# A change to a kernel

A Trainium2 kernel in raw Bass. Each change is traced through the code before it is run; then its result is given, and at the end why.

## The inputs

From the reference program:

~~~python
D_MODEL = 1024
BATCH = 1
SEQ = 512
DEPTH = 2
HEAD_DIM = 64
N_HEADS = D_MODEL // HEAD_DIM
ATTN_DIM = N_HEADS * HEAD_DIM
D_FF = 256 * ((8 * D_MODEL // 3 + 255) // 256)
ROPE_THETA = 10000.0
RMS_EPS = 1e-6
N_A_LAYERS = DEPTH // 2
N_B_LAYERS = DEPTH - N_A_LAYERS
MOBA_BLOCK = 256
MOBA_TOPK = 3
MOBA_Q_CHUNK = 16
DILATED_BRANCHES = ((128, 1), (512, 4), (2048, 16))
N_BRANCHES = len(DILATED_BRANCHES)
N_SUBLAYERS = 3
kernel_name = "yoco_moba_longnet_macaron_adaln"
_drawn_inputs = setup_inputs
def setup_inputs(seed: int = 0) -> dict:
    key = jax.random.key(seed)
    ks = jax.random.split(key, 17)
    D, F = D_MODEL, D_FF
    def w(k, shape, fan_in, gain=1.0):
        return jax.random.normal(k, shape, jnp.float32) * (gain * fan_in ** -0.5)
    def norm_gain(k, shape):
        return 1.0 + 0.05 * jax.random.normal(k, shape, jnp.float32)
    return {
        "x": jax.random.normal(ks[0], (BATCH, SEQ, D), jnp.float32),
        "c": jax.random.normal(ks[1], (BATCH, D), jnp.float32),
        "ada_w": w(ks[2], (DEPTH, D, N_SUBLAYERS * 3 * D), D, 0.5),
        "ada_b": 0.02 * jax.random.normal(ks[3], (DEPTH, N_SUBLAYERS * 3 * D), jnp.float32),
        "norm_g": norm_gain(ks[4], (DEPTH, N_SUBLAYERS, D)),
        "ffn_w_gate": w(ks[5], (DEPTH, 2, D, F), D),
        "ffn_w_up": w(ks[6], (DEPTH, 2, D, F), D),
        "ffn_w_down": w(ks[7], (DEPTH, 2, F, D), F),
        "moba_w_qkv": w(ks[8], (N_A_LAYERS, D, 3 * ATTN_DIM), D),
        "moba_w_o": w(ks[9], (N_A_LAYERS, ATTN_DIM, D), ATTN_DIM),
        "kv_ada_w": w(ks[10], (D, 2 * D), D, 0.5),
        "kv_ada_b": 0.02 * jax.random.normal(ks[11], (2 * D,), jnp.float32),
        "kv_norm_g": norm_gain(ks[12], (D,)),
        "kv_w": w(ks[13], (D, N_BRANCHES * 2 * ATTN_DIM), D),
        "dil_w_q": w(ks[14], (N_B_LAYERS, D, N_BRANCHES * ATTN_DIM), D),
        "dil_w_o": w(ks[15], (N_B_LAYERS, ATTN_DIM, D), ATTN_DIM),
        "final_g": norm_gain(ks[16], (D,)),
    }
def setup_inputs(seed=0):
    import zlib
    import numpy as np
    out = dict(_drawn_inputs(seed))
    spreads = {}
    factors = {'ada_b': 2.789, 'norm_g': 3.48, 'kv_ada_b': 8.0, 'kv_norm_g': 8.0}
    for name, (base, spread) in spreads.items():
        noise = np.random.default_rng([zlib.crc32(name.encode()), seed]).standard_normal(out[name].shape)
        drawn = base * np.exp(spread * noise) if base else spread * noise
        out[name] = __import__('jax').numpy.asarray(drawn.astype(out[name].dtype))
    for name, factor in factors.items():
        out[name] = (out[name] * factor).astype(out[name].dtype)
    return out
~~~

## The kernel

This version passes the check below. Parts that the changes do not touch are left out, as marked.

~~~python
from contextlib import ExitStack
import numpy as np
import concourse.bass as bass
from concourse import mybir
F32 = mybir.dt.float32
F32R = mybir.dt.float32r
BF16 = mybir.dt.bfloat16
ALU = mybir.AluOpType
ACT = mybir.ActivationFunctionType
P = 128
D = 1024
S = 512
# ... lines 13 to 16 left out
KT = D // P
FT = F // P
TT = S // P
G = HEADS // 4
HALF = HD // 2
NB = 3
# ... lines 23 to 30 left out
PHASES = (("ffn0", FFN_UNITS), ("mixA", 24), ("woA", 10), ("ffn1", FFN_UNITS), ("kv", 48),
          ("ffn2", FFN_UNITS), ("mixB", 24), ("woB", 10), ("ffn3", FFN_UNITS))
UNIT0, PAIR0 = {}, {}
_u = _p = 0
for _name, _n in PHASES:
    UNIT0[_name], PAIR0[_name] = _u, _p
    _u += _n
    _p += FT + 4 if _name[:3] == "ffn" else 0 if _name[:2] == "wo" else _n // 2
# ... lines 39 to 62 left out
FIRST_PRE = {"A": 8, "B": 10}
FIRST_SUBSTEPS = {"A": {0: (8,), 1: (9,)} | {step: SUBSTEPS[step] for step in range(2, 14)},
# ... lines 65 to 71 left out
X_FIRST = {"ffn0": 0, "woA": 4, "ffn1": 12, "ffn2": 16, "woB": 20, "ffn3": 28}
OUT_K = 6
OUT_N = OUT_K * P
OUT_PARTS = [(tile, (2 * j, 2 * j + 1)) for tile in range(2, KT) for j in range(OUT_K // 2)]
# ... lines 76 to 83 left out
OUT_BY_POOL = 5
OUT_IN_AHEAD = {"mixA": {10: (0,), 11: (1,), 12: (2,), 13: (3,), 14: (4,)}, "mixB": {11: (0, 1), 12: (2, 3), 13: (4,)}}
TAIL_BANK = {"woA": (0, 1, 2, 3, 4, 6, 5, 0), "woB": (0, 1, 2, 4, 5, 6, 7, 0)}
# ... lines 87 to 93 left out
ROT_LATE = (0, None, 1)
def build(nc, x_t, c_col, ada_first, ada, ada_bias, gains, gate_up, down, mixa_w, kv_w, mixb_w, cos_t, sin_t,
          mask_a, mask_b, ident_in, out):
    with ExitStack() as ctx:
        def sem(name):
            return ctx.enter_context(nc.semaphore(name))
        def sb(stack, name, shape, dt=F32):
            return stack.enter_context(nc.sbuf_tensor(name, shape, dt))
        x = sb(ctx, "x", [P, KT, S])
        h_hi = sb(ctx, "h_hi", [P, KT, S], F32R)
# ... lines 104 to 160 left out
        ps = ctx.enter_context(nc.psum_tensor("ps", [P, 8, 512], F32))
        flat = ps[:].rearrange("p b n -> p (b n)")
        rb = ps[:, 4, :]
        stat = ps[:, 5, 0:TT]
        shift_ps = ps[:, 5, 8:12]
        first_ps = [ps[:, (6, 7, 5)[k % 3], 0:2] for k in range(KT)]
# ... lines 167 to 169 left out
        O_BANK = {"A": 5, "B": 3}
        OT_BANK = {"A": 7, "B": 3}
# ... lines 172 to 174 left out
        dram_q = {"A": scratch("qa", (G, 1, 2, 2, P, S)), "B": scratch("qb", (G, NB, 2, 2, P, S))}
        dram_k = {"A": scratch("ka", (G, 1, 2, 2, P, S)), "B": scratch("kb", (G, NB, 2, 2, P, S))}
        dram_v = {"A": scratch("va", (G, 1, 4, P, TT * 2 * HD)), "B": scratch("vb", (G, NB, 4, P, TT * 2 * HD))}
# ... lines 178 to 202 left out
        xar_done, h_hi_done, h_lo_done = sem("xar_done"), sem("h_hi_done"), sem("h_lo_done")
        rope_done = sem("rope_done")
        q_stored, k_stored, v_stored = sem("q_stored"), sem("k_stored"), sem("v_stored")
        q_direct = sem("q_direct")
        q_landed, k_landed, v_landed = sem("q_landed"), sem("k_landed"), sem("v_landed")
# ... lines 208 to 210 left out
        s_done, negmax_done, exp_done = sem("s_done"), sem("negmax_done"), sem("exp_done")
# ... lines 212 to 214 left out
        ot_done = sem("ot_done")
        att_done = sem("att_done")
        out_in_low = sem("out_in_low")
        h_read = sem("h_read")
# ... lines 219 to 224 left out
        def classes(ap):
            return ap.rearrange("p (c l) -> p c l", c=4)
        def by_class(ap):
            return ap.rearrange("p (l c) -> p c l", c=4)
        def h_count(name):
            order = ("ffn0", "mixA", "woA", "ffn1", "kv", "ffn2", "mixB", "woB", "ffn3")
            return KT * order.index(name)
# ... lines 232 to 238 left out
        def w_dma(sp, u, slot, src, first=False):
# ... lines 240 to 243 left out
        def w_split_hi(act, u, slot, n=UNIT, first=False):
# ... lines 245 to 247 left out
            nc.scalar.copy(w_hi[:, slot, 0:n], w_raw[:, slot, 0:n]).then_inc(w_hi_done, 1)
# ... lines 249 to 256 left out
        def pe_k_tile(bank, slot, k4, in_hi, in_lo, k, last_k):
            for j in range(2):
                cols = slice(k4 * PAIR + j * P, k4 * PAIR + (j + 1) * P)
                mm = three_passes(ps[:, bank + j, :], w_hi[:, slot, cols], w_lo[:, slot, cols],
                                  in_hi[:, k, :], in_lo[:, k, :], k == 0, k == last_k)
            return mm
        def pe_k_tile_v(bank, slot, k4, k, last_k, in_hi=h_hi, in_lo=h_lo):
            cols = slice(k4 * PAIR, (k4 + 1) * PAIR)
            for t in range(TT):
                o = ps[:, bank + t // 2, (t % 2) * PAIR:(t % 2 + 1) * PAIR]
# ... lines 267 to 271 left out
        def pe_keep_busy(n, bank=0):
            for _ in range(n):
                nc.tensor.matmul(ps[:, bank, :], idle[:, 0:P], idle[:], start=True, stop=True)
# ... lines 275 to 300 left out
        def pe_first_pairs(pe):
            for k in range(KT):
# ... lines 303 to 308 left out
                for pair in range(2):
                    for half in range(2):
                        c = (2 * pair + k % 2) * PAIR + half * P
                        mm = three_passes(ps[:, 2 * pair + half, :], w_hi[:, j % 2, c:c + P],
                                          w_lo[:, j % 2, c:c + P], h_hi[:, k, :], h_lo[:, k, :],
# ... lines 314 to 338 left out
        def pe_late_pair(pe, name):
# ... lines 340 to 344 left out
            def rows(ks, halves=(0, 1)):
                for k in ks:
                    pe.wait_ge(late_lo_done, KT * e + k + 1)
                    for j in halves:
                        mm = three_passes(ps[:, j, :], weights(w_hi, k, j), weights(w_lo, k, j),
                                          h_hi[:, k, :], h_lo[:, k, :], k == 0, k == KT - 1)
# ... lines 351 to 401 left out
        def pe_pair(pe, u0, pair, bank, ks, in_hi, in_lo, k_ready=None, between=None):
# ... lines 403 to 415 left out
        def pe_ffn(pe, f):
            name = f"ffn{f}"
            u0, p0, h0 = UNIT0[name], PAIR0[name], h_count(name)
# ... lines 419 to 421 left out
            def body(i, block=None):
                for b in range(2):
                    between = (lambda: pe_ada_sum(pe, block)) if block is not None and b == 0 else None
                    pair = p0 + b - 2 if f == 2 and isinstance(i, int) and i == 0 else i * 2 + p0 + b
                    pe_pair(pe, i * 4 + u0 + 2 * b, pair, 2 * b, FULL_KS, h_hi, h_lo,
# ... lines 427 to 430 left out
            elif f == 0:
# ... lines 432 to 457 left out
        def pe_out_part(pe, name, part):
            tile, ks = part
            if ks[0] == 0:
                out_unit_ready(pe, name, tile)
                if tile < 3:
                    pe.wait_ge(pair_free, PAIR0[name] + (1 if tile < (2 if name == "woA" else 1) else 2))
                else:
                    pe.wait_ge(part_added, (0 if name == "woA" else KT) + tile - 2)
            for k in ks:
                if tile == 0 and k < OUT_BY_POOL:
                    pe.wait_ge(out_in_low, (0 if name == "woA" else OUT_BY_POOL) + k + 1)
                elif tile == 0:
                    pe.wait_ge(h_lo_done, h_count(name) + k + 1)
                cols = slice(k * P, (k + 1) * P)
                mm = three_passes(ps[:, tile % 3, :], w_hi[:, tile % 2, cols], w_lo[:, tile % 2, cols],
                                  h_hi[:, k, :], h_lo[:, k, :], k == 0, k == OUT_K - 1)
            if ks[-1] == OUT_K - 1:
                mm.then_inc(unit_used, 1)
        def pe_out_tail(pe, name, tile, k):
            slot, c = tile // 4, (tile % 4 * 2 + k - OUT_K) * P
            if k == OUT_K:
                if tile % 4 == 0:
                    out_unit_ready(pe, name, 8 + slot)
                if tile == 0:
                    pe.wait_ge(h_lo_done, h_count(name) + OUT_K + 1)
                scored = G * STEPS * (1 if name == "woA" else 2)
                if tile < 3:
                    pe.wait_ge(part_added, (0 if name == "woA" else KT) + (7, 8, 6)[tile])
                elif tile == KT - 1:
                    pe.wait_ge(x_first, X_FIRST[name] + 1)
                elif TAIL_BANK[name][tile] in (6, 7):
                    pe.wait_ge(pt_lo_done, scored)
                elif name == "woB" or tile == 4:
                    pe.wait_ge(negmax_done, scored)
                elif tile == 6:
                    pe.wait_ge(o_done, scored)
            elif tile == 0:
                pe.wait_ge(h_lo_done, h_count(name) + KT)
            mm = three_passes(ps[:, TAIL_BANK[name][tile], :], w_hi[:, slot, c:c + P], w_lo[:, slot, c:c + P],
                              h_hi[:, k, :], h_lo[:, k, :], k == OUT_K, k == KT - 1)
            if k == KT - 1:
                mm.then_inc(unit_used if tile % 4 == 3 else tile_done, 1)
        def pe_kv(pe):
            u0, p0, h0 = UNIT0["kv"], PAIR0["kv"], h_count("kv")
            def h_ready(pe, k):
                pe.wait_ge(h_lo_done, h0 + k + 1)
            def values(i):
                for j in range(4):
# ... lines 506 to 510 left out
                    for k in (2 * j, 2 * j + 1):
                        cols = slice(k % 2 * 2 * PAIR, (k % 2 + 1) * 2 * PAIR)
                        for t in range(TT):
                            tokens = slice(t * P, (t + 1) * P)
                            mm = three_passes(ps[:, V_BANK + t, :], kv_h_hi[:, k, tokens], kv_h_lo[:, k, tokens],
# ... lines 516 to 526 left out
        def pe_mixer(pe, name):
            layer = name[-1]
            is_a = layer == "A"
            nb = 1 if is_a else NB
            u0, p0, h0 = UNIT0[name], PAIR0[name], h_count(name)
# ... lines 532 to 534 left out
            def substep(g, n):
                pair, k = n // KT, n % KT
                unit = n // 4
                first = isinstance(g, int) and g == 0
                second = isinstance(g, int) and g == 1 and n < KT
# ... lines 540 to 542 left out
                if is_a:
# ... lines 544 to 550 left out
                    else:
                        mm = pe_k_tile(bank, unit % 2, k % 4, h_hi, h_lo, k, KT - 1)
                else:
# ... lines 554 to 559 left out
                    for j in range(2):
# ... lines 561 to 564 left out
                        mm = three_passes(ps[:, FIRST_BANKS[unit] if first else unit % 3, :], w_hi[:, unit % 2, cols],
                                          w_lo[:, unit % 2, cols], h_hi[:, kt, :], h_lo[:, kt, :],
# ... lines 567 to 569 left out
                elif n > 20 - 1 and not is_a and isinstance(g, int) and g == G - 1:
                    mm.then_inc(h_read, 1)
            def score(a, s):
                sl, i = (s // 4) % 2, s % 4
                if i == 0:
                    pe.wait_ge(k_landed, a * 512 + 128 * (hd0 + s // 4) + 128)
# ... lines 576 to 603 left out
            def weigh_v(a, s):
                sl, o_ps = (s // 4) % 2, ps[:, O_BANK[layer], 0:2 * HD]
# ... lines 606 to 620 left out
            def transpose_o(a, hp):
                pe.wait_ge(o_done, a * STEPS + st0 + (9 if hp == 0 else 16))
                pe.wait_ge(att_done, a * 2 + 2 * (st0 // STEPS) + hp + 1)
                for t in range(TT):
                    mm = nc.tensor.transpose(ps[:, OT_BANK[layer], t * P:(t + 1) * P],
                                             o_rows[:, t, hp * P:(hp + 1) * P], ident[:])
                mm.then_inc(ot_done, 1)
            def group(g, a, following):
# ... lines 629 to 637 left out
                wo = "wo" + layer
                def early(n):
                    if following is not None:
                        substep(following, n)
                    else:
                        pe_out_part(pe, wo, OUT_AHEAD[n])
# ... lines 644 to 649 left out
                for s in range(STEPS):
# ... lines 651 to 654 left out
                    if s == 15:
                        early(0)
# ... lines 657 to 664 left out
                early(1)
                transpose_p(a, 15)
                weigh_v(a, 14)
                early(2)
                weigh_v(a, 15)
                early(3)
                transpose_o(a, 1)
                if following is None:
                    early(4)
# ... lines 674 to 676 left out
            wo, a = "wo" + layer, G - 1
            for s in range(STEPS):
# ... lines 679 to 682 left out
                for part in subs[:1]:
                    pe_out_part(pe, wo, part)
                if s == 15:
                    pe_out_tail(pe, wo, 0, OUT_K)
                if s >= 1:
                    transpose_p(a, s - 1)
                for part in subs[1:]:
                    pe_out_part(pe, wo, part)
                if s == 15:
                    pe_out_tail(pe, wo, 2, OUT_K)
                if s >= 2:
                    weigh_v(a, s - 2)
            pe_out_tail(pe, wo, 3, OUT_K)
            transpose_p(a, 15)
            weigh_v(a, 14)
            pe_out_tail(pe, wo, 1, OUT_K)
            weigh_v(a, 15)
            pe_out_tail(pe, wo, 4, OUT_K)
            transpose_o(a, 1)
            for tile in (5, 6):
                pe_out_tail(pe, wo, tile, OUT_K)
            for tile in range(KT - 1):
                pe_out_tail(pe, wo, tile, KT - 1)
            for k in (OUT_K, KT - 1):
                pe_out_tail(pe, wo, KT - 1, k)
        def ada_dma(sp, block, k, first=False):
# ... lines 709 to 758 left out
        def mod_store(dve, block):
# ... lines 760 to 763 left out
            at = slice(block, block + 1) if isinstance(block, int) else bass.ds(block, 1)
# ... lines 765 to 793 left out
        def late_high(act, name, n, col_n):
            act.wait_ge(col_ready, col_n)
            nc.scalar.activation(h_hi[:, n, :], x[:, n, :], ACT.Copy, scale=a_col[:, n:n + 1]).then_inc(late_hi_done, 1)
        def late_low(dve, name, n):
            dve.wait_ge(late_hi_done, KT * LATE.index(name) + n + 1)
            nc.vector.scalar_tensor_tensor(out=h_lo[:, n, :], in0=x[:, n, :], scalar=a_col[:, n:n + 1],
                                           in1=h_hi[:, n, :].bitcast(F32), op0=ALU.mult,
# ... lines 801 to 805 left out
        def late_scale(dve, name):
# ... lines 807 to 812 left out
            view = by_class if name == "mixA" else classes
            for j in range(2):
                nc.vector.tensor_tensor(view(scaled[:, j, :]), classes(ps[:, j, :]), classes(factor),
# ... lines 816 to 829 left out
        def dve_norm(dve, name, r, block, gain_row, col_n):
            h0, view = h_count(name), by_class if name == "mixA" else classes
            to_hi, to_lo = (kv_h_hi, kv_h_lo) if name == "kv" else (h_hi, h_lo)
# ... lines 833 to 840 left out
            def low(k):
                dve.wait_ge(h_hi_done, h0 + k + 1)
                nc.vector.scalar_tensor_tensor(out=view(to_lo[:, k, :]), in0=classes(tmp[:, 3 + k % 2, :]),
# ... lines 844 to 860 left out
        def dve_first(dve):
# ... lines 862 to 868 left out
            def low(k):
                dve.wait_ge(h_hi_done, k + 1)
                nc.vector.scalar_tensor_tensor(out=h_lo[:, k, :], in0=tmp[:, 3 + k % 2, :],
                                               scalar=mod[:, 0, k:k + 1], in1=h_hi[:, k, :].bitcast(F32),
# ... lines 873 to 904 left out
            for b in range(2):
                dve.wait_ge(silu_done, b + 1)
                nc.vector.tensor_tensor(prod[:, b, :], ps[:, 2 * b + 1, :], silu_g[:, b, :],
# ... lines 908 to 915 left out
        def act_first(act):
# ... lines 917 to 925 left out
            for k in range(KT):
                act.wait_ge(xar_done, k + 1)
                nc.scalar.activation(h_hi[:, k, :], tmp[:, 3 + k % 2, :], ACT.Identity,
                                     bias=mod[:, 0, k:k + 1]).then_inc(h_hi_done, 1)
# ... lines 930 to 933 left out
            nc.scalar.activation(silu_g[:, 0, :], ps[:, 0, :], ACT.Silu).then_inc(silu_done, 1)
            act.wait_ge(unit_used, 4)
            nc.scalar.activation(silu_g[:, 1, :], ps[:, 2, :], ACT.Silu).then_inc(silu_done, 1)
            w_split_hi(act, 5, 1)
            for b in range(2):
                act.wait_ge(pair_free, b + 3)
                nc.scalar.copy(act_hi[:, b:b + 1, :], prod[:, b:b + 1, :]).then_inc(act_hi_done, 1)
# ... lines 941 to 949 left out
        def next_rows(dve, block, rows):
            h0 = h_count("ffn2")
            def low(k):
                dve.wait_ge(h_hi_done, h0 + k + 1)
                nc.vector.scalar_tensor_tensor(out=h_lo[:, k, :], in0=next_tmp[:, k % 2, :],
                                               scalar=mod[:, block, k:k + 1], in1=h_hi[:, k, :].bitcast(F32),
# ... lines 956 to 965 left out
        def next_high(act, block, rows):
            x0 = KT * NORMS.index("ffn2")
            for k in rows:
                act.wait_ge(xar_done, x0 + k + 1)
                nc.scalar.activation(h_hi[:, k, :], next_tmp[:, k % 2, :], ACT.Identity,
                                     bias=mod[:, block, k:k + 1]).then_inc(h_hi_done, 1)
        def act_norm(act, name, block):
            x0, view = KT * NORMS.index(name), by_class if name == "mixA" else classes
            to_hi = kv_h_hi if name == "kv" else h_hi
            for k in range(KT):
# ... lines 976 to 978 left out
                nc.scalar.activation(view(to_hi[:, k, :]), classes(tmp[:, 3 + k % 2, :]), ACT.Identity,
                                     bias=mod[:, block, k:k + 1]).then_inc(h_hi_done, 1)
# ... lines 981 to 983 left out
            if name in LATE:
                act.wait_ge(xar_done, x0 + KT)
                nc.scalar.copy(late_views(name)[0], rb).then_inc(rb_kept_done, 1)
# ... lines 987 to 1020 left out
        def dve_residual(dve, name, u0, p0, ks, r, res, block, factor, col_n, ada_block=None, late=None):
# ... lines 1022 to 1028 left out
            def body(i, last):
                for b in range(2):
# ... lines 1031 to 1038 left out
                    for j in range(2):
                        n = i * 4 + 2 * b + j
                        nc.vector.scalar_tensor_tensor(
                            out=x[:, bass.ds(n, 1), :], in0=ps[:, 2 * b + j:2 * b + j + 1, :],
# ... lines 1043 to 1057 left out
        def act_ffn(act, f, r_next, late=None):
            name = f"ffn{f}"
            u0, p0 = UNIT0[name], PAIR0[name]
            def body(i, last=False):
                for b in range(2):
# ... lines 1063 to 1065 left out
                    nc.scalar.activation(silu_g[:, b, :], ps[:, 2 * b, :], ACT.Silu).then_inc(silu_done, 1)
# ... lines 1067 to 1069 left out
                    t = slice(t, t + 1) if isinstance(t, int) else bass.ds(t, 1)
                    nc.scalar.copy(act_hi[:, t, :], prod[:, b:b + 1, :]).then_inc(act_hi_done, 1)
# ... lines 1072 to 1079 left out
        def dve_ffn(dve, f, r_next, block, col_n, late=None):
# ... lines 1081 to 1083 left out
            def space_free():
                dve.wait_ge(k_stored, 16 * (4 if f == 1 else 16))
                dve.wait_ge(v_stored, 16 * (4 if f == 1 else 16))
                dve.wait_ge(q_stored, 16 * (16 if f == 3 else 4))
            if f == 3:
                space_free()
            def body(i, q0=None, block=None, summed=None):
                for b in range(2):
                    u, p, t = i * 4 + u0 + 2 * b, i * 2 + p0 + b, i * 2 + b
                    w_split_lo(dve, u + 2, 0)
                    if f in (1, 2) and isinstance(i, int) and 2 * i + b == 2 * f - 2:
# ... lines 1095 to 1101 left out
                    nc.vector.tensor_tensor(prod[:, b, :], ps[:, 2 * b + 1, :], silu_g[:, b, :],
# ... lines 1103 to 1105 left out
                    at = slice(t, t + 1) if isinstance(t, int) else bass.ds(t, 1)
# ... lines 1107 to 1115 left out
            elif f == 0:
# ... lines 1117 to 1131 left out
        def sp_ffn(sp, f):
# ... lines 1133 to 1148 left out
            elif f == 0:
# ... lines 1150 to 1189 left out
        def rope_multiply(dve, x1, x2, rope_n, halves=(0, 1), early=False):
# ... lines 1191 to 1193 left out
            for half in halves:
                for n in (2 * half, 2 * half + 1):
                    src, table = factors[n]
                    op = nc.vector.tensor_tensor(tmp[:, n, :], ps[:, src, :], table[:], ALU.mult)
                if half == 0 and early:
# ... lines 1199 to 1201 left out
        def rope_add(pool, pair, n, late=None, half_n=None):
            if late is not None:
                pool.wait_ge(late_rope, 2 * LATE.index(late) + 1)
            elif half_n is not None:
# ... lines 1206 to 1213 left out
            elif half_n is not None:
# ... lines 1215 to 1217 left out
        def rot_high(act, n, busy, busy_n, late=None):
            if busy is None:
                for half in range(2):
                    act.wait_ge(rope_done, n * 2 + half + 1)
                    op = nc.scalar.copy(rot_buffer(late)[:, 0, half, :], rotated[:, half, :])
# ... lines 1223 to 1226 left out
            nc.scalar.copy(rot_buffer(late)[:, 0], rotated[:]).then_inc(rot_hi_done, 1)
# ... lines 1228 to 1232 left out
        def rot_store(pool, n, dst, dst_sem, late=None):
            st = rot_buffer(late)
            pool.wait_ge(rot_lo_done, n + 1)
            pool.sem_inc(carrier, 1)
            pool.dma_start(dst.rearrange("a h p t -> p a h t"), st.bitcast(F32)).then_inc(dst_sem, 16)
        def v_part(half, part):
            return v_out[:, :, 2 * half:2 * half + 2, part, :].rearrange("p j t d -> p t j d")
        def v_ps(bank, half):
            return ps[:, bank + half, :].rearrange("p (t j d) -> p t j d", t=2, j=4)
        def v_high(act, bank, n, used):
            act.wait_ge(unit_used, used)
            act.wait_ge(v_stored, n * 16)
            for half in range(2):
                nc.scalar.copy(v_part(half, 0), v_ps(bank, half)).then_inc(v_hi_done, 1)
# ... lines 1247 to 1253 left out
        def v_store(pool, pair, dst):
            pool.wait_ge(pair_free, pair + 3)
            pool.sem_inc(carrier, 1)
            pool.dma_start(dst.rearrange("j p n -> p j n"),
# ... lines 1258 to 1262 left out
        def v_both_ps(q, half):
            return ps[:, V_BANK + 2 * half:V_BANK + 2 * half + 2, q * PAIR:(q + 1) * PAIR].rearrange(
                "p t (j d) -> p t j d", j=4)
        def act_kv(act, block):
            u0, n0 = UNIT0["kv"], rope_before("kv") // 2
            def body(i, first=False):
                if first:
                    w_split_hi(act, i * 8 + u0 + 5, 1)
                    rot_high(act, n0, k_stored, 64)
                for j in range(6 if first else 2, 10):
                    w_split_hi(act, i * 8 + u0 + j, j % 2)
                    if j in (4, 6):
                        n = j // 2 - 2
                        rot_high(act, i * 2 + n + n0, k_stored, i * 32 + 16 * n + 64)
                act.wait_ge(unit_used, i * 8 + u0 + 8)
                act.wait_ge(v_stored, i * 32 + 64)
                for half in range(2):
                    for q in range(2):
                        nc.scalar.copy(v_both_part(q, half, 0), v_both_ps(q, half)).then_inc(v_hi_done, 1)
# ... lines 1282 to 1324 left out
        def pool_kv(pool):
            p0 = PAIR0["kv"]
            def body(i, first=False):
                for q in range(2):
                    n = i * 2 + q + rope_before("kv") // 2
                    rope_add(pool, i * 4 + p0 + q, n, "kv" if first and q == 0 else None)
                    rot_store(pool, n, dram_k["B"].rearrange("g b a h p t -> (g b) a h p t")
                              .rearrange("(n q) a h p t -> n q a h p t", q=2)[i, q], k_stored)
# ... lines 1333 to 1364 left out
        def load_rows(sp, tile, dram, a, j, copy, part, landed, n_b=None):
            n_b = dram.shape[1] if n_b is None else n_b
            for half in range(2):
                row = 64 * copy + 32 * half
# ... lines 1369 to 1371 left out
        def head_free(sp, layer, a, j, done):
            if layer == "A" and isinstance(a, int) and a == 0 and j == 0:
                return
            if layer == "B" and isinstance(a, int) and a == 0 and j == 1:
                sp.wait_ge(done, 4 * HEADS)
                return
            sp.wait_ge(done, (a * 4 + (0 if layer == "A" else HEADS) + j - 1) * 4 + 1)
        def load_k(sp, layer, a, j):
            if j == 0:
                sp.wait_ge(k_stored, (a + 1) * 16 if layer == "A" else 16 * 16)
            head_free(sp, layer, a, j, s_done)
            for copy in range(2):
                load_rows(sp, k_hi, dram_k[layer], a, j, copy, 0, k_landed)
                load_rows(sp, k_lo, dram_k[layer], a, j, copy, 1, k_landed)
        def load_v(sp, layer, a, j):
            if j == 0:
                sp.wait_ge(v_stored, (a + 1) * 16 if layer == "A" else 16 * 16)
            head_free(sp, layer, a, j, pv_done)
            nb = 1 if layer == "A" else NB
            sp.dma_start(v_st[:, j % 2, 0:nb].rearrange("p b t a d -> p b (t a d)").bitcast(F32),
                         dram_v[layer][a, :, j].rearrange("b p n -> p b n")).then_inc(v_landed, 16)
        def q_rows(sp, src, n, b, landed):
            sp.wait_ge(rot_lo_done, n + 1)
            for part in range(2):
                for half in range(2):
                    row = 64 * part + 32 * half
                    sp.dma_start(q_st[row:row + 32, 0, b, :].bitcast(F32),
                                 src[0:32, part, half, :].bitcast(F32)).then_inc(landed, 16)
        def load_q(sp, layer, a, j):
            first = isinstance(a, int) and a == 0 and j == 0
            if layer == "A" and first:
                q_rows(sp, rot_st, rope_before("mixA") // 2 + 1, 0, q_landed)
                return
            if layer == "B" and j == 0:
                direct = (1, 2) if first else (2,)
                sp.wait_ge(q_stored, a * 48 + 64 + 48 - 16 * len(direct))
                head_free(sp, layer, a, j, s_done)
                for part in range(2):
                    load_rows(sp, q_st, dram_q[layer], a, j, part, part, q_landed, 3 - len(direct))
                for b in direct:
                    q_rows(sp, rot_buffer(ROT_LATE[b] if first else None),
                           a * 3 + rope_before("mixB") // 2 + b, b, q_direct)
                return
            if j == 0:
                sp.wait_ge(q_stored, (a + 1) * 16)
            elif j == 1 and layer == "B":
                sp.wait_ge(q_stored, a * 48 + 64 + 48)
            head_free(sp, layer, a, j, s_done)
            for part in range(2):
                load_rows(sp, q_st, dram_q[layer], a, j, part, part, q_landed)
        def mixer_bases(name):
            is_a = name[-1] == "A"
            return is_a, 1 if is_a else NB, 0 if is_a else HEADS, 0 if is_a else STEPS * G
        def sp_mixer(sp, name, weights):
            layer, u0 = name[-1], UNIT0[name]
            for j in range(3):
                w_dma(sp, u0 + j, j % 2, weights[j])
            load_tables(sp, name)
            w_dma(sp, u0 + 3, 1, weights[3])
            def group(g, a, gemm, attend):
                def unit(j):
                    if gemm:
                        w_dma(sp, g * 6 + u0 + j, j % 2, weights[g * 6 + j])
                early = not attend and layer == "B"
                loaded = layer == "B" and isinstance(a, int) and a == 0
                if early:
                    load_k(sp, layer, g, 0)
                    load_v(sp, layer, g, 0)
                unit(4)
                for j in range(3):
                    if early and j == 1:
                        load_k(sp, layer, g, 1)
                    if early and j == 2:
                        load_v(sp, layer, g, 1)
                    if attend and not (loaded and j == 0):
                        load_k(sp, layer, a, j + 1)
                    if j == 0:
                        unit(5)
                    if attend:
                        load_q(sp, layer, a, j + 1)
                    if attend and not (loaded and j == 0):
                        load_v(sp, layer, a, j + 1)
                    unit(6 + j)
                if gemm and layer == "A":
                    load_q(sp, layer, g, 0)
                    load_k(sp, layer, g, 0)
                    unit(9)
                    load_v(sp, layer, g, 0)
                elif gemm:
                    if not early:
                        load_k(sp, layer, g, 0)
                        load_v(sp, layer, g, 0)
                    unit(9)
                    load_q(sp, layer, g, 0)
            group(0, None, True, False)
            group(1, 0, True, True)
            with sp.Fori(2, G) as g:
                group(g, g - 1, True, True)
            a = G - 1
            for j, after_q, after_v in ((0, (), (28, 29)), (1, (30,), (31,)), (2, (32,), (33,))):
                load_k(sp, layer, a, j + 1)
                load_q(sp, layer, a, j + 1)
                for n in after_q:
                    w_dma(sp, u0 + n, n % 2, weights[n])
                load_v(sp, layer, a, j + 1)
                for n in after_v:
                    w_dma(sp, u0 + n, n % 2, weights[n])
        def act_mixer(act, name):
            is_a, nb, hd0, st0 = mixer_bases(name)
            u0 = UNIT0[name]
            rope0 = rope_before(name) // 2
            def rot(g, pair):
                first = isinstance(g, int) and g == 0
                if first and pair < 2 or first and not is_a:
                    rot_high(act, rope0 + pair, None, 0, ROT_LATE[pair])
                    return
                if is_a and isinstance(g, int) and g == 1 and pair == 0:
                    act.wait_ge(q_landed, 64)
                    rot_high(act, g * 2, q_stored, 16)
                    return
                if is_a:
                    n, busy, busy_n = g * 2 + pair, (k_stored, q_stored)[pair], g * 16 + 16 * pair
                else:
                    n, busy, busy_n = g * 3 + rope0 + pair, q_stored, g * 48 + 64 + 16 * pair
                    if pair == 0 and not (isinstance(g, int) and g == 0):
# ... lines 1497 to 1504 left out
            def round_pt(a, s):
                w = (s % 4 + 1 if is_a else 6) * P
                act.wait_ge(t_done, a * STEPS + st0 + s + 1)
                nc.scalar.copy(pt_hi[:, s % 2, 0:w], pt_ps[:, 0:w]).then_inc(pt_hi_done, 1)
            def att_copy(a, hp):
                act.wait_ge(ot_done, a * 2 + 2 * (st0 // STEPS) + hp + 1)
                bank, n = OT_BANK[name[-1]], a * 2 + hp
                n = slice(n, n + 1) if isinstance(n, int) else bass.ds(n, 1)
                nc.scalar.copy(att[:, n, :], ps[:, bank:bank + 1, :]).then_inc(att_done, 1)
            def group(g, a, gemm, attend, early):
                def split(j):
                    if gemm:
                        out = isinstance(g, int) and g * 6 + j >= 6 * G
                        w_split_hi(act, g * 6 + u0 + j, j % 2, OUT_N if out else UNIT)
                if not attend:
                    split(5)
                    rot(g, 0)
                    split(6)
                    rot(g, 1)
                    split(7)
                    if is_a:
                        v_high(act, mixa_bank(g, 2), g, g * 6 + u0 + 6)
                        split(8)
                    else:
                        split(8)
                        rot(g, 2)
                    return
                for s in range(STEPS):
                    if s == (12 if is_a else 11):
                        att_copy(a, 0)
                    if s >= 1:
                        round_pt(a, s - 1)
                    exp(a, s)
                    if s in SPLIT_HI:
                        split(SPLIT_HI[s])
                    if gemm and s in ROT_HI[name]:
                        rot(g, ROT_HI[name][s])
                    if gemm and is_a and s == 14:
                        v_high(act, mixa_bank(g, 2), g, g * 6 + u0 + 6)
                    if not early:
                        for k in OUT_IN_AHEAD[name].get(s, ()):
                            act_out_in(act, "wo" + name[-1], k)
# ... lines 1547 to 1555 stand in the diff
            wo, a = "wo" + name[-1], G - 1
            for s in range(STEPS):
                if s == (12 if is_a else 11):
                    att_copy(a, 0)
                if s >= 1:
                    round_pt(a, s - 1)
                exp(a, s)
                for k in OUT_IN.get(s, ()):
                    act_out_in(act, wo, k)
# ... lines 1565 to 1571 stand in the diff
            if name == "woA" and k in (0, 4):
                act.wait_ge(unit_used, UNIT0[name] - (1 if k == 0 else 0))
            elif k < OUT_BY_POOL and k % 2 == 0 and name == "woB":
                act.wait_ge(h_read, k // 2 + 1)
            if k >= OUT_K - 2:
                act.wait_ge(att_done, (0 if name == "woA" else KT) + k + 2)
# ... lines 1578 to 1588 stand in the diff
            act.wait_ge(stat_done, r)
            act.wait_ge(rope_done, 16 if name == "woA" else 64)
            for n in range(KT):
                act.wait_ge(x_first, X_FIRST[name] + n + 1)
                if n >= 3:
                    act.wait_ge(sum_done, n - 2 + 9 * (r - 1))
                nc.scalar.activation(tmp[:, n % 2 if n else 2, :], x[:, n, :], ACT.Square).then_inc(sq_done, 1)
                if n == 3:
                    w_split_hi(act, u0 + 10, 0)
            w_split_hi(act, u0 + 11, 1)
        def pool_out_in(pool, name, k):
            pool.wait_ge(h_hi_done, h_count(name) + k + 1)
            nc.gpsimd.tensor_tensor(classes(h_lo[:, k, :]), out_view(name)(att[:, k, :]),
                                    classes(h_hi[:, k, :].bitcast(F32)),
                                    ALU.subtract).then_inc(out_in_low, 1)
        def dve_out_in(dve, name, k, src=None):
            dve.wait_ge(h_hi_done, h_count(name) + k + 1)
            src = att[:, k, :] if src is None else src
            nc.vector.tensor_tensor(classes(h_lo[:, k, :]), out_view(name)(src),
                                    classes(h_hi[:, k, :].bitcast(F32)),
                                    ALU.subtract).then_inc(h_lo_done, k + 1 if k == OUT_BY_POOL else 1)
        def dve_out_low(dve, name, n):
            w_split_lo(dve, UNIT0[name] + n, n % 2, OUT_N if n < 8 else UNIT)
        def dve_out_add(dve, name, n):
            dve.wait_ge(unit_used, UNIT0[name] + n + 1)
            nc.vector.scalar_tensor_tensor(out=x[:, n, :], in0=ps[:, n % 3, :], scalar=g_col[:, n:n + 1],
                                           in1=x[:, n, :], op0=ALU.mult, op1=ALU.add).then_inc(part_added, 1)
        def dve_out_tail(dve, name, r):
            u0 = UNIT0[name]
            dve_out_in(dve, name, KT - 1, ps[:, OT_BANK[name[-1]], :])
            def add_square(n):
                dve.wait_ge(sq_done, n + 8 * r + 1)
# ... lines 1621 to 1623 left out
            for n in range(KT):
                if n % 4 == 3:
                    dve.wait_ge(unit_used, u0 + 9 + n // 4)
                else:
                    dve.wait_ge(tile_done, (0 if name == "woA" else 6) + n - n // 4 + 1)
                if n == 0:
                    dve.wait_ge(part_added, KT if name == "woA" else 2 * KT)
                nc.vector.scalar_tensor_tensor(out=x[:, n, :], in0=ps[:, TAIL_BANK[name][n], :],
# ... lines 1632 to 1638 left out
        def dve_mixer(dve, name, g_block, col_n, stored):
# ... lines 1640 to 1652 left out
            def o_scale(a, s):
# ... lines 1654 to 1658 left out
                parts = ps[:, O_BANK[name[-1]], 0:2 * HD].rearrange("p (h d) -> p d h", h=2)
                o_sum = ps[:, O_BANK[name[-1]], (2 + s % 2) * HD:(3 + s % 2) * HD]
# ... lines 1661 to 1671 left out
            def read_out(g, pair, half):
# ... lines 1673 to 1675 left out
                elif is_a:
                    bank = mixa_bank(g, pair)
                    rope_multiply(dve, bank, bank + 1, g * 4 + rope0 + 2 * pair, (half,),
                                  isinstance(g, int) and g == 0)
                else:
                    banks = 2 * pair % 3, (2 * pair + 1) % 3
                    if isinstance(g, int) and g == 0:
                        banks = FIRST_BANKS[2 * pair:2 * pair + 2]
                    rope_multiply(dve, *banks, g * 6 + rope0 + 2 * pair, (half,), isinstance(g, int) and g == 0)
            def rot_n(g, pair):
                return g * (2 if is_a else 3) + rope0 // 2 + pair
            def group(g, a, gemm, attend, early):
                def split(j):
                    if gemm:
                        out = isinstance(g, int) and g * 6 + j >= 6 * G
                        w_split_lo(dve, g * 6 + u0 + j, j % 2, OUT_N if out else UNIT)
                if not attend:
                    for pair in range(3):
                        if pair == 0:
# ... lines 1695 to 1700 left out
                            mod_store(dve, stored)
                            split(5)
                            rot_low(dve, rot_n(g, 0), ROT_LATE[0])
# ... lines 1704 to 1713 left out
                            split(8)
                        if pair == 1 or not is_a:
                            rot_low(dve, rot_n(g, pair), ROT_LATE[pair])
                    return
                first = isinstance(g, int) and g == 1
                if first:
                    read_out(g, 0, 0)
                    read_out(g, 0, 1)
                for s in range(STEPS):
                    negated_max(a, s)
                    if s in SPLIT_LO:
                        split(SPLIT_LO[s])
                    halves = READ_OUT[name].get(s, ()) if gemm and not (first and s <= 2) else ()
                    for pair, half in halves[:1]:
                        read_out(g, pair, half)
                    if s >= 1:
                        split_pt(a, s - 1)
                    for pair, half in halves[1:]:
                        read_out(g, pair, half)
                    if s >= 2:
                        o_scale(a, s - 2)
                    if gemm and s in ROT_LO[name]:
                        rot_low(dve, rot_n(g, ROT_LO[name][s]))
                split_pt(a, 15)
                o_scale(a, 14)
                o_scale(a, 15)
                if early:
                    split(8)
            group(0, None, True, False, True)
            groups(dve, is_a, lambda g: group(g, g - 1, True, True, True))
            group(G - 1, G - 2, True, True, False)
            wo, a = "wo" + name[-1], G - 1
# ... lines 1746 to 1754 stand in the diff
                    split_pt(a, s - 1)
                for k in OUT_IN.get(s, ()):
                    dve_out_in(dve, wo, k)
                if s >= 2:
                    o_scale(a, s - 2)
                if s in OUT_ADD:
                    dve_out_add(dve, wo, OUT_ADD[s])
            dve_out_add(dve, wo, 7)
            split_pt(a, 15)
            o_scale(a, 14)
            o_scale(a, 15)
        def pool_mixer(pool, name):
            layer = name[-1]
            is_a, nb, hd0, st0 = mixer_bases(name)
            p0, rope0 = PAIR0[name], rope_before(name)
            def group(g, last=False):
                for pair in range(3):
                    p = g * 3 + p0 + pair
                    if is_a and pair == 2:
# ... lines 1774 to 1779 stand in the diff
                        out_low()
                    first = isinstance(g, int) and g == 0
                    rope_add(pool, p, n, name if pair == 0 and first else None,
                             (1 if is_a else 1 + pair) if pair > 0 and first else None)
                    if not is_a:
                        if pair == 2:
                            pool.wait_ge(q_direct, g * 64 + 128)
                        if pair == 1 and first:
                            pool.wait_ge(q_stored, 64 + 16)
# ... lines 1789 to 1796 stand in the diff
                        rot_store(pool, n, dram_k["A"][g, 0], k_stored)
            def out_low():
                for k in range(OUT_BY_POOL):
                    pool_out_in(pool, "wo" + layer, k)
            group(0)
            with pool.Fori(1, G - 1) as g:
                group(g)
            group(G - 1, True)
            w_split_lo(pool, UNIT0["wo" + layer] + 9, 1)
        block = ctx.enter_context(nc.Block())
        @block.sync
        def _(sp):
            sp.dma_start(c_in[:], c_col).then_inc(c_landed, 16)
            for n in range(X_PARTS):
                part = slice(n * KT // X_PARTS, (n + 1) * KT // X_PARTS)
                sp.dma_start(x[:, part, :], x_t[:, part, :]).then_inc(x_in[n], 16)
            first_w_dma(sp, 0)
            sp.dma_start(mod_bias[:], ada_bias).then_inc(consts_in, 16)
            sp.dma_start(gain[:], gains).then_inc(consts_in, 16)
            sp.dma_start(ident[:], ident_in).then_inc(consts_in, 16)
            for n, v in enumerate(FIRST_ORDER):
                first_dma(sp, v)
                if n in (3, 8, 12):
                    first_w_dma(sp, {3: 1, 8: 2, 12: 3}[n])
            sp_ffn(sp, 0)
            sp_mixer(sp, "mixA", mixa_w)
            sp_ffn(sp, 1)
            sp_kv(sp)
            sp_ffn(sp, 2)
            sp_mixer(sp, "mixB", mixb_w)
            sp_ffn(sp, 3)
            for k in range(KT):
# ... lines 1829 to 1832 left out
        def _(act):
# ... lines 1834 to 1843 left out
            act_out_tail(act, "woA", 2)
# ... lines 1845 to 1858 left out
            act_out_tail(act, "woB", 5)
# ... lines 1860 to 1864 left out
        def _(dve):
# ... lines 1866 to 1878 left out
            dve_out_tail(dve, "woA", 2)
# ... lines 1880 to 1893 left out
            dve_out_tail(dve, "woB", 5)
# ... lines 1895 to 1978 left out
    order = class_order()
# ... lines 1980 to 2036 left out
~~~

## The check

Each version is built for the chip and then run in the instruction-level simulator with its race detector on. The run must end, and the outputs must be finite and agree with the reference within bounds. A version can fail by a data race, a semaphore race, a deadlock, NaN or inf, wrong values, a read of memory that it has not written, or a refusal by the build. The simulator fills memory that was never written with NaN and refuses most reads of bytes that still belong to an earlier tile.

## Change 1, to the kernel above

~~~diff
--- before.py
+++ after.py
@@ -1547,9 +1547,9 @@
                 round_pt(a, 15)
                 if early:
                     split(8)
-                att_copy(a, 1)
-                if not early:
-                    act_out_in(act, "wo" + name[-1], OUT_BY_POOL)
+                    att_copy(a, 1)
+                else:
+                    act_out_bank(act, "wo" + name[-1], OUT_BY_POOL)
             group(0, None, True, False, True)
             groups(act, is_a, lambda g: group(g, g - 1, True, True, True))
             group(G - 1, G - 2, True, True, False)
@@ -1565,7 +1565,7 @@
                 if s in OUT_HIGH:
                     act_out_high(act, wo, OUT_HIGH[s])
             round_pt(a, 15)
-            act_out_last(act, wo)
+            act_out_bank(act, wo, KT - 1)
         def out_view(name):
             return by_class if name == "woA" else classes
         def act_out_in(act, name, k):
@@ -1578,11 +1578,13 @@
             nc.scalar.copy(classes(h_hi[:, k, :]), out_view(name)(att[:, k, :])).then_inc(h_hi_done, 1)
         def act_out_high(act, name, n):
             w_split_hi(act, UNIT0[name] + n, n % 2, OUT_N if n < 8 else UNIT)
-        def act_out_last(act, name):
-            act.wait_ge(ot_done, KT if name == "woA" else 2 * KT)
-            nc.scalar.copy(classes(h_hi[:, KT - 1, :]),
+        def act_out_bank(act, name, k):
+            if name == "woB" and k < OUT_K and k % 2 == 0:
+                act.wait_ge(h_read, k // 2 + 1)
+            act.wait_ge(ot_done, k + (1 if name == "woA" else KT + 1))
+            nc.scalar.copy(classes(h_hi[:, k, :]),
                            out_view(name)(ps[:, OT_BANK[name[-1]], :])).then_inc(h_hi_done, 1)
-            act.wait_ge(h_hi_done, h_count(name) + KT)
+            act.wait_ge(h_hi_done, h_count(name) + k + 1)
             act.sem_inc(att_done, 1)
         def act_out_tail(act, name, r):
             u0 = UNIT0[name]
@@ -1746,9 +1748,10 @@
             dve.wait_ge(mod_ready, g_block + 1)
             nc.vector.tensor_scalar(g_col[:], mod[:, g_block, :], 1.0, None, ALU.mult).then_inc(col_ready, 1)
             dve.wait_ge(col_ready, col_n)
-            dve_out_in(dve, wo, OUT_BY_POOL)
             for s in range(STEPS):
                 negated_max(a, s)
+                if s == 0:
+                    dve_out_in(dve, wo, OUT_BY_POOL, ps[:, OT_BANK[name[-1]], :])
                 if s in OUT_LOW:
                     dve_out_low(dve, wo, OUT_LOW[s])
                 if s >= 1:
@@ -1774,6 +1777,9 @@
                         if last:
                             out_low()
                         v_store(pool, p, dram_v["A"][g, 0])
+                        if isinstance(g, int) and g == 0:
+                            pool.wait_ge(k_landed, 128)
+                            rot_store(pool, n, dram_q["A"][g, 0], q_stored)
                         continue
                     n = g * (2 if is_a else 3) + rope0 // 2 + pair
                     if last and pair == 2:
@@ -1789,8 +1795,8 @@
                         rot_store(pool, n, dram_q["B"][g, pair], q_stored,
                                   ROT_LATE[pair] if isinstance(g, int) and g == 0 else None)
                     elif isinstance(g, int) and g == 0:
-                        dst, stored = ((dram_k, k_stored), (dram_q, q_stored))[pair]
-                        rot_store(pool, n, dst["A"][g, 0], stored, ROT_LATE[pair])
+                        if pair == 0:
+                            rot_store(pool, n, dram_k["A"][g, 0], k_stored, ROT_LATE[pair])
                     elif pair == 0:
                         rot_store(pool, n, dram_q["A"][g, 0], q_stored)
                     else:
~~~

### Trace

1. The diff, hunk by hunk.
 - ACT `group`: with `early` false, `att_copy(a, 1)` and `act_out_in(.., 5)` become `act_out_bank(.., 5)`. It touches `att[:, 5]`, `h_hi[:, 5]`, the OT bank (7 for A, 3 for B), `ot_done`, `att_done` and `h_hi_done`.
 - ACT end of mixer: `act_out_last` becomes `act_out_bank(.., KT - 1)`.
 - Definition: `act_out_bank` takes k, with an `h_read` wait for even k below 6 in woB.
 - DVE: `dve_out_in(.., 5)` moves behind `negated_max(a, 0)` and reads the OT bank instead of `att`.
 - Pool, mixA group 0, pair 2: after `v_store` it adds a wait `k_landed >= 128` and the Q `rot_store` to `dram_q["A"][0, 0]`.
 - Pool, mixA group 0, pair 1: the Q store is removed there.

2. Counts in `act_out_bank`. G is 4, so a = G-2 = 2. The old `att_copy(2, 1)` waited `ot_done >= 2*2+0+1+1 = 6` for A and `4+8+2 = 14` for B. The new wait is `5+1 = 6` and `5+9 = 14`. For k = 7 it is 8 and 16, as in the old `KT` and `2 * KT`. `h_hi_done` reaches h_count+6 with k = 5, since `OUT_IN_AHEAD` gives k = 0..4 earlier on ACT. The counts agree.

3. `att_done`. The sixth copy used to increment it once, and now `act.sem_inc(att_done, 1)` does. That is a sequencer increment, which does not itself await the datapath, but `act.wait_ge(h_hi_done, h_count(name) + k + 1)` stands before it. The total is unchanged, so `act_out_in` for k = 6, waiting `0+6+2 = 8`, still follows `att_copy(3, 0)`. In the printed lines `att[:, 5]` has no remaining reader, because both `out_in` uses now take the bank.

4. Reuse of `h_hi[:, 5]`. For woA, k = 4 already waited `unit_used`. For woB, k = 4 already waited `h_read >= 3`. ACT is strict FIFO, so k = 5 stands behind both. No wait was lost here.

5. Can ACT and DVE collide on the OT bank? The Trainium skill's PSUM page says even two reads of one bank and quadrant by different engines collide. `dve.wait_ge(h_hi_done, h_count(name) + k + 1)` places the DVE read after ACT's copy. DVE reads one PSUM tensor and one SBUF tensor, which is legal, and it is the form `dve_out_tail` already uses.

6. Can PE overwrite the bank before DVE reads it? `att_done` no longer covers the DVE read. In A, the next printed writer of bank 7 is `transpose_o(3, 0)`, waiting `o_done >= 3*16+9 = 57`. That count rests on the scaling of step 8, many DVE instructions after s = 0; the increment inside `o_scale` is left out. In B, bank 3 also holds `O_BANK`, so `weigh_v(3, 0)` at s = 2 is the next writer. It needs the step-0 probabilities from `split_pt(a, 0)`, issued on DVE at s = 1, after `dve_out_in` at s = 0. The exact wait is left out, yet the data flow is there.

7. Does the moved `dve_out_in` deadlock? DVE now does `negated_max(3, 0)` first, which needs `score(3, 0)` from PE. PE must not wait for `h_lo_done >= h_count+6` before that score. Tile 0, k = 5 is the waiting part, and its place depends on `OUT_AHEAD`, whose lines are left out. If `early(4)` held it, PE and DVE would block each other. Nothing printed puts it there, and this stays open.

8. The Pool move: variable and buffer. At pair 2, `n` keeps pair 1's value, `0*2 + rope0//2 + 1`, which is Q's rotation. `ROT_LATE[1]` is None, and the new call defaults to None, so `rot_st` is stored in both. ACT's next overwrite of `rot_st`, `rot(1, 0)`, waits `q_landed >= 64` and then `rot_high(act, g * 2, q_stored, 16)`. It is still protected.

9. The wait `k_landed >= 128`. `load_k(A, 0, 0)` makes 2 copies x 2 parts x 2 halves x 16 = 128. The next load is behind `head_free`, `s_done >= (0+0+1-1)*4+1 = 1`, which needs the first score, itself waiting `k_landed >= 128`. Thus other increments cannot fill the count. SP's load needs `k_stored >= 16`, stored at Pool pair 0, before the new wait. No cycle appears.

10. Who reads `dram_q["A"][0, 0]`, and what tells it that the store landed? `load_q(A, 0, 0)` takes the direct path and returns without any `q_stored` wait. `load_q(A, 0, 1)` in `group(1, 0, ..)` reads the DRAM copy for j = 1. Its branches are `if j == 0` and `elif j == 1 and layer == "B"`, so with layer A neither wait runs. Only `head_free` remains, `s_done >= 1`. The same holds for j = 2 and 3, with `s_done` 5 and 9.

11. What used to stand in front of that read? SP passes `load_v(A, 0, 0)` first, with `sp.wait_ge(v_stored, 16)`. In the old Pool order the Q store was started before the V store on the same Pool queue, so V's completion was a later event of that queue. The skill's DMA page says completion of one DMA does not prove an earlier one's data landed, so on the chip this was weak. Still, it was the one printed relation placing the Q store ahead of the read. Now V is stored first and Q after it, so `v_stored` says nothing of Q.

12. Can another path carry it? `s_done >= 1` comes from a score using directly copied Q rows and `k_landed`, and the Q store begins only after that same `k_landed >= 128`. PE and Pool are released together. The one printed waiter on `q_stored` in this stretch is ACT's `rot(1, 0)`. SP does `unit(5)` (unit 11 of the mixer) before `load_q(0, 1)`, which would need unit 9's splits. If ACT's `rot(1, 0)` preceded that split, the order would survive. The tables `SPLIT_HI` and `ROT_HI` are left out. Pair 0 is read out around the first steps and unit 9 is needed from substep 12, so the split may well precede the rotation.

13. Weighing. The PSUM rewrite closes by counts and engine order. The possible cycle of step 7 rests on an unseen table. The DRAM read of Q heads 1 to 3 in mixA group 0 has no printed wait on the moved store, and the change removed the queue relation that stood before it. The forecast is a data race between the Pool's Q store and SP's `load_q(A, 0, 1)`, with the ACT split path as the main reason it could still pass.

Verdict before the run: it fails with a data race (chance of passing: 40 in 100).

### Result

The version failed with a data race.

~~~text
RaceCondition: Single-core race (core 0)
READ(qa) without proper synchronization with prior op WRITE(qa) that updates q_stored to 16, but this READ only waited on q_stored >= 0. Both are SDMA packets (numbered per (queue, engine) ring, over the whole run, in the order their producers registered them): prior is packets on SWDGE queue 0 (qPoolDynamic) engines 0,1,2,3,4,5,6,7,8,9,10,11,12,13,14,15 (#2 on engine 0); current is packets on HWDGE queue of SP (qSPDynamicHW) engines 0,1,2,3,4,5,6,7,8,9,10,11,12,13,14,15 (#176 on engine 0): different DMA queues, and nothing but a waited semaphore orders packets across queues. Remedy: wait the  [cut]
Prior Instruction I-8182 :  PL DMACopy out=[dt.float32@qa_set:[[512, 128], [65536, 4], [1, 512]]] in=[dt.float32@rot_st_set:[[2048, 128], [512, 4], [1, 512]]] queue=qPoolDynamic mode=Copy oob_is_err=True cce_op=AluOpType.bypass single_packet=False ant_dge_precooked=False  update:S[q_stored]+=16
Current Instruction I-392 :  SP DMACopy wait:S[s_done]>=1 out=[dt.float32@q_st_set+1536:[[3072, 32], [1, 512]]] in=[dt.float32@qa_set+16384:[[512, 32], [1, 512]]] queue=qSPDynamicHW mode=Copy oob_is_err=True cce_op=AluOpType.bypass single_packet=False ant_dge_precooked=True  update:S[q_landed]+=16
~~~

## Trying a fix

Step 10 found this fault. I-392 is `load_q(A, 0, 1)`: offset 16384 is row 32 x 512, and its only wait is `s_done` >= 1. I-8182 is the moved Pool store. SP must wait `q_stored` >= 16 at j = 1, which also covers j = 2 and 3.

~~~diff
--- before.py
+++ after.py
@@ -1417,4 +1417,6 @@
             elif j == 1 and layer == "B":
                 sp.wait_ge(q_stored, a * 48 + 64 + 48)
+            elif j == 1 and isinstance(a, int) and a == 0:
+                sp.wait_ge(q_stored, 16)
             head_free(sp, layer, a, j, s_done)
             for part in range(2):
~~~

The full 16 proves the Q store landed. Pool reaches that store after `v_stored` and `k_landed` work that SP has already issued, so no cycle forms. The next `q_stored` increment follows ACT's own wait for 16, so it cannot spoil the count. Later groups already wait at j = 0. The remaining risk is the untested bank handover near the end of each mixer, with the `OUT_AHEAD` order of step 7 left out. Chance of passing: 85 in 100.

The patched version passed the check.

The run confirms that the added wait cures the race; the patched version was not run on a chip. Only the wait is new: the change stays whole, and SP may hold its later loads until Q lands. The forecast's "`v_stored` and `k_landed` work that SP has already issued" is false for `v_stored`: Pool's own V store raises it, and SP only waits on it. No other printed load needs the mend.

## Why change 1 failed

The rule comes from the message and the DMA page: nothing but a waited semaphore orders packets across queues.

In the kernel before, the same read had no wait on `q_stored` but was covered. Q was stored before V on one SWDGE queue, and SP passed `sp.wait_ge(v_stored, ...)` with value 16 in `load_v(A, 0, 0)`.

A chip has the same hazard: the read can fetch stale Q rows from DRAM. Whether a given run on a chip would do so was not tried.

The trace in hindsight. The forecast was right. Steps 10 to 12 decided it, naming the store, the read and the lost V cover.

Step 11 is false in "so on the chip this was weak". The Trainium skill's DMA page says SWDGE posts from all 16 engines, and each increment lands only after every earlier write of its engine. `v_stored` at 16 therefore covered the earlier Q store. The page's counterexample is a later k = 1 DMA on HWDGE.

Step 12 left the ACT split path open on omitted tables; the message settles that it gave no order. Steps 6 and 7 also leaned on omitted lines. The patched version keeps the PSUM rewrite and the moved `dve_out_in`, and its run showed neither a deadlock nor a race in the simulator.

To carry over. When a DMA store moves behind another store on its queue, list the readers of its destination and find, for each, the wait that proves it landed. A reader that relied on the other store's semaphore needs another wait that proves that the moved store landed, such as one for the full count of the moved store's own semaphore.
